# A change to a kernel

A Trainium2 kernel in raw Bass. Each change is traced through the code before it is run; then its result is given, and at the end why.

## The inputs

From the reference program:

~~~python
D_MODEL = 1024
BATCH = 1
SEQ = 256
DEPTH = 2
HEAD_DIM = 64
N_HEADS_DIFF = 4
N_HEADS_DIL = 6
N_HEADS_MOBA = 6
N_HEADS_MIX = N_HEADS_DIFF + N_HEADS_DIL + N_HEADS_MOBA
MIX_WIDTH = N_HEADS_MIX * HEAD_DIM
DIFF_HALF = HEAD_DIM // 2
ROPE_THETA = 500000.0
ROPE_FRACTION = 4
DILATED_PAIRS = ((128, 1), (512, 4), (2048, 16))
MOBA_BLOCK = 256
MOBA_TOPK = 3
MOBA_Q_CHUNK = 64
Q_BLOCK = 128
MEM_LEN = 256
N_HEADS_MEM = 4
MEM_WIDTH = N_HEADS_MEM * HEAD_DIM
D_FF = -(-(8 * D_MODEL) // (3 * 256)) * 256
EPS = 1e-6
kernel_name = "hymba_style_diff_dilated_moba_hybrid"
_drawn_inputs = setup_inputs
def setup_inputs(seed: int = 0) -> dict:
    key = jax.random.key(seed)
    ks = iter(jax.random.split(key, 40))
    def nrm(shape, scale):
        return jax.random.normal(next(ks), shape, dtype=jnp.float32) * scale
    def gain(shape):
        return 1.0 + nrm(shape, 0.02)
    L = DEPTH
    return {
        "x": nrm((BATCH, SEQ, D_MODEL), 1.0),
        "mem": nrm((BATCH, MEM_LEN, D_MODEL), 1.0),
        "positions": jnp.broadcast_to(jnp.arange(SEQ, dtype=jnp.int32)[None, :], (BATCH, SEQ)),
        "norm_mix": gain((L, D_MODEL)),
        "w_in": nrm((L, D_MODEL, 3 * MIX_WIDTH), D_MODEL ** -0.5),
        "qn_diff": gain((L, DIFF_HALF)),
        "kn_diff": gain((L, DIFF_HALF)),
        "lambda_q1": nrm((L, DIFF_HALF), 0.1),
        "lambda_k1": nrm((L, DIFF_HALF), 0.1),
        "lambda_q2": nrm((L, DIFF_HALF), 0.1),
        "lambda_k2": nrm((L, DIFF_HALF), 0.1),
        "subln_diff": gain((L, HEAD_DIM)),
        "qn_dil": gain((L, HEAD_DIM)),
        "kn_dil": gain((L, HEAD_DIM)),
        "qn_moba": gain((L, HEAD_DIM)),
        "kn_moba": gain((L, HEAD_DIM)),
        "w_out": nrm((L, MIX_WIDTH, D_MODEL), MIX_WIDTH ** -0.5),
        "norm_cross": gain((L, D_MODEL)),
        "norm_mem": gain((L, D_MODEL)),
        "w_mq": nrm((L, D_MODEL, MEM_WIDTH), D_MODEL ** -0.5),
        "w_mkv": nrm((L, D_MODEL, 2 * MEM_WIDTH), D_MODEL ** -0.5),
        "qn_mem": gain((L, HEAD_DIM)),
        "kn_mem": gain((L, HEAD_DIM)),
        "w_mo": nrm((L, MEM_WIDTH, D_MODEL), MEM_WIDTH ** -0.5),
        "norm_ffn": gain((L, D_MODEL)),
        "w_gate_up": nrm((L, D_MODEL, 2 * D_FF), D_MODEL ** -0.5),
        "w_down": nrm((L, D_FF, D_MODEL), D_FF ** -0.5),
    }
def setup_inputs(seed=0):
    import zlib
    import numpy as np
    out = dict(_drawn_inputs(seed))
    spreads = {}
    factors = {'norm_mix': 2.747,
     'qn_diff': 6.413,
     'kn_diff': 6.077,
     'lambda_q1': 8.0,
     'subln_diff': 4.376,
     'qn_dil': 8.0,
     'kn_dil': 8.0,
     'qn_moba': 8.0,
     'kn_moba': 8.0,
     'norm_cross': 8.0,
     'norm_mem': 8.0,
     'qn_mem': 8.0,
     'kn_mem': 8.0,
     'norm_ffn': 2.97}
    for name, (base, spread) in spreads.items():
        noise = np.random.default_rng([zlib.crc32(name.encode()), seed]).standard_normal(out[name].shape)
        drawn = base * np.exp(spread * noise) if base else spread * noise
        out[name] = __import__('jax').numpy.asarray(drawn.astype(out[name].dtype))
    for name, factor in factors.items():
        out[name] = (out[name] * factor).astype(out[name].dtype)
    return out
~~~

## The kernel

This version passes the check below. Parts that the changes do not touch are left out, as marked.

~~~python
import math
from contextlib import ExitStack
import numpy as np
import concourse.bass as bass
from concourse import mybir
P = 128
F32 = mybir.dt.float32
F32R = mybir.dt.float32r
I32 = mybir.dt.int32
ALU = mybir.AluOpType
ACT = mybir.ActivationFunctionType
AX_X = mybir.AxisListType.X
D = 1024
SEQ = 256
DEPTH = 2
HD = 64
HEADS = 16
DIFF, DIL, MOBA = 4, 6, 6
MEM_HEADS = 4
MEM_W = MEM_HEADS * HD
FF = 2816
EPS = 1e-6
THETA = 500000.0
T = SEQ // P
KC = D // P
HALF = KC // 2
NCHUNK = 3 * D // 512
FCH = FF // P
PAIRS = FCH // 2
RING = 3
U_QKV, U_MKV, U_OUT, U_MQ, U_MO, U_FFN = 0, 12, 14, 18, 20, 21
UNITS = U_FFN + 3 * PAIRS
FILLS = UNITS // RING
# ... lines 34 to 41 stand in the diff
DUOS = NS // 2
HEADS_OF = [(d,) if d < DIFF else (2 * d - DIFF, 2 * d - DIFF + 1) for d in range(DUOS)]
NEG = -1.0e30
GROUPS = 2 * DIFF + DIL + MOBA
ROT = ((2 * DIFF, 32, 4, 0, 0), (DIL + MOBA, 64, 8, DIFF * HD, 4))
# ... lines 47 to 49 left out
        self.sem, self.per_layer = sem, per_layer
    def at(self, layer, k):
        return layer * self.per_layer + k
def trunk(nc, x, mem, positions, w, gains, consts, out):
    with ExitStack() as ctx:
        def sb(name, shape, dt=F32):
            return ctx.enter_context(nc.sbuf_tensor(name, shape, dt))
        def signal(name, per_layer=1):
            return Signal(ctx.enter_context(nc.semaphore(name)), per_layer)
        raw = [sb(f"raw{s}", [P, 2048]) for s in range(RING)]
        whi = [sb(f"whi{s}", [P, 2048], F32R) for s in range(RING)]
        wlo = [sb(f"wlo{s}", [P, 2048], F32R) for s in range(RING)]
        xs = sb("xs", [P, T, D])
# ... lines 63 to 69 stand in the diff
        prob = [sq[:, 512 * b:512 * b + 512] for b in range(4)]
        probT_all = sb("probT", [P, 3 * 512])
        probT = [probT_all[:, 512 * b:512 * b + 512] for b in range(3)]
        kvm = sb("kvm", [P, T, 2 * MEM_W])
        kmT = sb("kmT", [P, 2, SEQ])
        qm = sb("qm", [P, T, MEM_W])
        qmT = sb("qmT", [P, 2, SEQ])
        om = sb("om", [P, T, MEM_W])
        ahi = [sb(f"ahi{b}", [P, SEQ], F32R) for b in range(2)]
        alo = [sb(f"alo{b}", [P, SEQ], F32R) for b in range(2)]
        gate_n = [qkv[:, 0, 256 * b:256 * b + 256] for b in range(2)]
        silu_g = [qkv[:, 0, 512 + 256 * b:768 + 256 * b] for b in range(2)]
        act_f = [qkv[:, 0, 1024 + 256 * b:1280 + 256 * b] for b in range(2)]
        rs_diag = qkv[:, 1, 0:SEQ]
        rs_row = qkv[:, 1, SEQ:2 * SEQ]
        m_probT = [qkv[:, 0, 512 * i:512 * i + 512] for i in range(4)]
        rope, rope_dve = (probT_all[:, 768 * e:768 * e + 768].rearrange("p (i n) -> p i n", i=4) for e in range(2))
        g_mix = sb("g_mix", [P, D])
# ... lines 88 to 90 left out
        ident = ident_sb[:]
# ... lines 92 to 95 left out
        g_sub, g_qm, g_km = (small[:, :, HD * i:HD * i + HD] for i in range(3))
# ... lines 97 to 112 left out
        mx = sb("mx", [P, NS, T])
        nm = sb("nm", [P, NS, T])
        zs = sb("zs", [P, NS, T])
        rz = sb("rz", [P, HEADS, T])
# ... lines 117 to 119 left out
        ps = ctx.enter_context(nc.psum_tensor("ps", [P, 8, 512], F32))
        def banks(a, b):
            return ps[:, a:b, :].rearrange("p b n -> p (b n)")
        def half_of(a, h):
            return a[:, 4 * h:4 * h + 4, :].rearrange("p k n -> p (k n)")
# ... lines 125 to 130 stand in the diff
        s_ident = signal("identity_loaded")
        s_freq = signal("frequencies_loaded")
        s_table = signal("table_loaded")
# ... lines 134 to 151 left out
        t0_done = signal("first_tile_summed", 3)
# ... lines 153 to 155 left out
        xn_ready = signal("xn_ready", 4 * X_BUILDS)
        t_ps = signal("t_ps", 4 * X_BUILDS)
        t_hi = signal("t_hi", 4 * X_BUILDS)
# ... lines 159 to 168 stand in the diff
        mq_sum = signal("mq_sum", 1)
        mq_out = signal("mq_out", T)
        sqr = signal("sqr", 4)
# ... lines 172 to 177 left out
        scores = signal("scores", DUOS)
        nmax = signal("nmax", NS)
        probs = signal("probs", NS)
        combined = signal("combined", DIFF)
        pT_ps = signal("pT_ps", HEADS)
        pT_act = signal("pT_act", HEADS // 2)
# ... lines 184 to 189 stand in the diff
        m_pT_act, m_pT_dve = signal("m_pT_act", 2), signal("m_pT_dve", 2)
        m_pT_ps, m_pv = (signal(n, 4) for n in ("m_pT_ps", "m_pv"))
        om_ready, omT_ps, om_hi, om_lo = (signal(n, T) for n in ("om_ready", "omT_ps", "om_hi", "om_lo"))
# ... lines 193 to 201 left out
        def rotary(y, rot, scratch):
            groups, width, half, col, tab = rot
            v = y[:, :, col:col + groups * width].rearrange("p t (g w) -> p t g w", w=width)
            x1, x2 = v[:, :, :, 0:half], v[:, :, :, half:2 * half]
            size = T * groups * half
            m = [scratch[:, i, 0:size].rearrange("p (t g f) -> p t g f", t=T, f=half) for i in range(4)]
# ... lines 208 to 212 left out
        def raw_level(layer, u, pair=0):
# ... lines 214 to 221 left out
        def used_before(layer, u, pair=0):
            return used[u % RING].at(layer, fill(u, pair))
        def used_after(layer, u, pair=0):
# ... lines 225 to 227 left out
        def _(sp):
# ... lines 229 to 276 left out
        def _(pool):
# ... lines 278 to 281 left out
            def link(ins):
                links[0] += 1
                ins.then_inc(pool_chain.sem, 1)
                pool.wait_ge(pool_chain.sem, links[0])
# ... lines 286 to 314 left out
            for layer in range(DEPTH):
# ... lines 316 to 318 left out
                pool.dma_start(xn[:], mem_rows).then_inc(mem_in.sem, 16)
# ... lines 320 to 327 left out
                for part in range(2):
# ... lines 329 to 335 left out
                    cols = sum(groups * width for groups, width, *_ in own)
# ... lines 337 to 367 left out
        def _(act):
            act.dma_start(g_mix[:], gains["norm_mix"][0:1, :].to_broadcast((P, D))).then_inc(s_gmix0.sem, 16)
            act.dma_start(ident, consts["ident"]).then_inc(s_ident.sem, 16)
            act.dma_start(freqs[:], consts["freqs"]).then_inc(s_freq.sem, 16)
            def split_hi(layer, u, pair=0, n=2048):
                s = u % RING
                act.wait_ge(raw_in[s].sem, raw_level(layer, u, pair))
                if layer or u >= RING:
                    act.wait_ge(used[s].sem, used_before(layer, u, pair))
                act.activation(whi[s][:, 0:n], raw[s][:, 0:n], ACT.Copy).then_inc(hi_done[s].sem, 1)
# ... lines 378 to 387 stand in the diff
                else:
                    act.wait_ge(x_new.sem, x_new.at(layer, 2 * n - 1 + t))
                ins = act.activation(sq[:, t * D:(t + 1) * D], xs[:, t, :], ACT.Square,
# ... lines 391 to 393 left out
            for layer in range(DEPTH):
                for t in range(T):
                    if layer == 0 and t == 1:
                        split_hi(0, 0)
# ... lines 398 to 400 left out
                    for q in (2 * t, 2 * t + 1):
                        x_hi(layer, X_MIX, q)
                if layer == 0:
                    split_hi(0, 1)
# ... lines 405 to 407 left out
                def chunk_out(c):
# ... lines 409 to 414 left out
                    ins.then_inc(proj_out.sem, 1)
                for c in range(NCHUNK - 1):
# ... lines 417 to 426 left out
                    if c < 4:
                        act.wait_ge(proj_out.sem, proj_out.at(layer, c + 1))
                        if c >= 2:
                            act.wait_ge(scaled.sem, scaled.at(layer, 1))
                        act.activation(sq[:].rearrange("p (t n) -> p t n", t=T)[:, :, 512 * (c % 2):512 * (c % 2) + 512],
                                       qkv[:, :, 512 * c:512 * c + 512], ACT.Square).then_inc(sqr.sem, 1)
# ... lines 433 to 445 left out
                for n, dst in enumerate((qT, kT)):
                    act.wait_ge(qkT_ps.sem, qkT_ps.at(layer, 2 * n + 1))
                    act.activation(half_of(dst, 0), banks(0, 2), ACT.Copy).then_inc(qkT_act.sem, 1)
                def exps(n):
                    act.wait_ge(nmax.sem, nmax.at(layer, n + 1))
                    for t, (a, b) in enumerate(((0, P), (P, 3 * P))):
                        ins = act.activation(prob[n % 4][:, a:b], prob[n % 4][:, a:b], ACT.Exp,
                                             bias=nm[:, n, t:t + 1], scale=-1.0,
                                             accum_out=zs[:, n, t:t + 1])
                    ins.then_inc(probs.sem, 1)
                def probT_out(m):
                    act.wait_ge(pT_ps.sem, pT_ps.at(layer, m + 1))
                    if m >= 3:
# ... lines 459 to 485 stand in the diff
                act.activation(kmT[:].rearrange("p j n -> p (j n)"), ps[:, 3, :], ACT.Copy)\
                    .then_inc(kmT_out.sem, 1)
                split_hi(layer, 19, n=4 * MEM_W)
                for q in range(2):
                    x_hi(layer, X_CROSS, q)
                squares_of_x(layer, 1, 0)
                split_hi(layer, 20)
                def query_out(t):
# ... lines 494 to 497 left out
                    act.activation(qm[:, t, :], ps[:, 4 + t, 0:MEM_W], ACT.Copy).then_inc(mq_out.sem, 1)
                def queryT_out(t):
                    act.wait_ge(qmT_ps.sem, qmT_ps.at(layer, t + 1))
                    act.activation(qmT[:, :, t * P:(t + 1) * P], ps[:, 6 + t, 0:SEQ].rearrange("p (j n) -> p j n", j=2),
                                   ACT.Copy).then_inc(qmT_out.sem, 1)
# ... lines 503 to 509 left out
                for i in range(4):
                    if i == 2:
                        for n in range(2):
                            act.wait_ge(m_pT_ps.sem, m_pT_ps.at(layer, n + 1))
                            act.activation(m_probT[n], ps[:, 4 + n, :], ACT.Copy).then_inc(m_pT_act.sem, 1)
# ... lines 515 to 556 left out
        def _(dve):
            links = [0]
            def link(ins):
                links[0] += 1
                ins.then_inc(dve_chain.sem, 1)
                dve.wait_ge(dve_chain.sem, links[0])
# ... lines 563 to 567 left out
            def rsqrt(n):
                v, h, y, t = (a[:, 0:n] for a in (nv, nh, ny, nt))
                dve.tensor_scalar(h, v, -0.5, None, ALU.mult)
                link(dve.tensor_scalar(y.bitcast(I32), v.bitcast(I32), -0.5, 1597463007.0, ALU.mult, ALU.add))
                for _ in range(3):
                    link(dve.tensor_tensor(t, y, h, ALU.mult))
                    link(dve.tensor_tensor(t, t, y, ALU.mult))
                    link(dve.scalar_tensor_tensor(y, t, 1.5, y, ALU.add, ALU.mult))
            def mean_eps(dst, sums, width):
                link(dve.tensor_scalar(dst, sums, 1.0 / width, EPS, ALU.mult, ALU.add))
            def roots_of_x(layer, n, norm):
                dve.wait_ge(ss_done.sem, ss_done.at(layer, norm + 1))
                mean_eps(nv[:, 0:T], ss[:], D)
                rsqrt(T)
                dve.tensor_copy(rs[:, n, :], ny[:, 0:T]).then_inc(rs_ready.sem, 1)
            def gain_x(gain, q):
                t, h = divmod(q, 2)
                cols = slice(512 * h, 512 * h + 512)
                dve.tensor_tensor(xn[:, t, cols], xs[:, t, cols], gain[:, cols], ALU.mult).then_inc(xn_ready.sem, 1)
            def x_lo(layer, b, q):
# ... lines 588 to 598 stand in the diff
                link(dve.tensor_tensor(squares, y, y, ALU.mult))
                link(dve.tensor_reduce(nh[:, 0:T * heads], squares, AX_X, ALU.add))
                mean_eps(nv[:, 0:T * heads], nh[:, 0:T * heads], HD)
                rsqrt(T * heads)
                return ny[:, 0:T * heads].rearrange("p (t h) -> p t h", t=T)
            def per_head(r, heads):
                return r.unsqueeze(3).to_broadcast((P, T, heads, HD))
            def every_head(gain, heads):
                return gain.unsqueeze(1).unsqueeze(1).to_broadcast((P, T, heads, HD))
            def add_to_x(layer, stage, t, unit, bank, scale=None):
                if t == 0:
                    dve.wait_ge(t0_done.sem, t0_done.at(layer, stage + 1))
                else:
                    dve.wait_ge(used[unit[0] % RING].sem, used_after(layer, *unit))
                for c in range(2):
                    cols = slice(512 * c, 512 * c + 512)
                    if scale is None:
# ... lines 616 to 646 left out
            for layer in range(DEPTH):
# ... lines 648 to 689 left out
                for c in range(NCHUNK):
# ... lines 691 to 706 left out
                    if c == 4:
                        dve.wait_ge(qkT_ps.sem, qkT_ps.at(layer, 2))
                        dve.tensor_copy(half_of(qT, 1), banks(2, 4)).then_inc(qkT_dve.sem, 1)
                dve.wait_ge(qkT_ps.sem, qkT_ps.at(layer, 4))
                dve.tensor_copy(half_of(kT, 1), banks(2, 4)).then_inc(qkT_dve.sem, 1)
                def mask_max(n):
                    head, _, rows = SOFTMAXES[n]
# ... lines 714 to 720 left out
                    for t, (a, b) in enumerate(((0, P), (P, 3 * P))):
                        ins = dve.tensor_tensor_reduce(prob[n % 4][:, a:b], ps[:, n % 2, a:b], masks[:, kind, a:b],
                                                       -float(rows) ** -0.5, -3.0 * NEG, ALU.add, ALU.min,
                                                       nm[:, n, t:t + 1])
                    ins.then_inc(nmax.sem, 1)
                def combine(h):
                    n = 2 * h
                    dve.wait_ge(probs.sem, probs.at(layer, n + 2))
                    link(dve.reciprocal(lam_z[:, 0, :], zs[:, n + 1, :]))
                    link(dve.scalar_tensor_tensor(lam_z[:, 1, :], lam_z[:, 0, :], neg_lam[:, layer:layer + 1],
                                                  zs[:, n, :], ALU.mult, ALU.mult))
                    p1, p2 = prob[n % 4], prob[(n + 1) % 4]
                    for t, (a, b) in enumerate(((0, P), (P, 3 * P))):
                        ins = dve.scalar_tensor_tensor(p1[:, a:b], p2[:, a:b], lam_z[:, 1, t:t + 1], p1[:, a:b],
                                                       ALU.mult, ALU.add)
                    ins.then_inc(combined.sem, 1)
                def probT_out(m):
                    dve.wait_ge(pT_ps.sem, pT_ps.at(layer, m + 1))
# ... lines 739 to 779 stand in the diff
                link(dve.tensor_tensor(y, y, per_head(r, MEM_HEADS), ALU.mult))
                dve.tensor_tensor(y, y, every_head(g_km[:, layer, :], MEM_HEADS), ALU.mult).then_inc(km_ready.sem, 1)
                dve.wait_ge(s_gain_x.sem, s_gain_x.at(layer, 16 * 2))
                for t in range(T):
                    add_to_x(layer, 0, t, (U_OUT + 3,), lambda t, c: (6, 4)[c] + t)
                    gain_tile(layer, 0, t, g_cross)
                    for q in (2 * t, 2 * t + 1):
                        x_lo(layer, X_CROSS, q)
                dve.wait_ge(ss_done.sem, ss_done.at(layer, 2))
                link(dve.tensor_scalar(var_x[:], ss[:], EPS / D, EPS * EPS, ALU.mult, ALU.add))
                def q_scale(t):
                    dve.wait_ge(mq_out.sem, mq_out.at(layer, t + 1))
                    link(dve.tensor_tensor(om[:, t, :], qm[:, t, :], qm[:, t, :], ALU.mult))
                    link(dve.tensor_reduce(nh[:, 0:4], om[:, t, :].rearrange("p (h d) -> p h d", d=HD), AX_X, ALU.add))
                    link(dve.tensor_scalar(nv[:, 0:4], nh[:, 0:4], 1.0 / HD, var_x[:, t:t + 1], ALU.mult, ALU.add))
                    rsqrt(4)
                    link(dve.tensor_scalar(qscale[:, t, :], ny[:, 0:4], float(HD) ** -0.5, None, ALU.mult))
                def mem_max(i):
# ... lines 798 to 801 left out
                    dve.scalar_tensor_tensor(nm[:, j:j + 3:2, t], mx[:, j:j + 3:2, t], -1.0,
                                             qscale[:, t, j:j + 3:2], ALU.mult, ALU.mult).then_inc(m_max.sem, 1)
# ... lines 804 to 814 left out
                def mem_lo(t):
                    dve.wait_ge(om_hi.sem, om_hi.at(layer, t + 1))
                    tok = slice(t * P, (t + 1) * P)
                    dve.tensor_tensor(tlo[:, 0:2, tok], ps[:, 6 + t, SEQ:2 * SEQ].rearrange("p (j n) -> p j n", j=2),
                                      thi[:, 0:2, tok].bitcast(F32), ALU.subtract).then_inc(om_lo.sem, 1)
# ... lines 820 to 840 left out
                dve.tensor_copy(rs_row, ps[:, 2, 0:SEQ]).then_inc(row_out.sem, 1)
                dve.wait_ge(row_out.sem, row_out.at(layer, 1))
                def gate_step(pair, b):
# ... lines 844 to 846 left out
                    dve.tensor_tensor(gate_n[b], ps[:, b, 0:256], rs_row, ALU.mult).then_inc(gate_done.sem, 1)
                def glu_step(pair, b):
                    f = pair * 2 + b
                    dve.wait_ge(silu_done.sem, silu_done.at(layer, f + 1))
                    dve.tensor_tensor(act_f[b], ps[:, b, 256:512], silu_g[b], ALU.mult).then_inc(glu.sem, 1)
# ... lines 852 to 880 left out
                for t in range(T):
                    add_to_x(layer, 2, t, (U_FFN + 2, PAIRS - 1), lambda t, c: 4 + 2 * c + t, rs[:, 1, :])
                    if layer + 1 < DEPTH:
                        if t == 0:
                            dve.wait_ge(s_gmix.sem, s_gmix.at(layer, 16))
                        else:
                            for q in range(2):
                                x_lo(layer + 1, X_MIX, q)
                        gain_tile(layer, 2, t, g_mix)
        @block.tensor
        def _(pe):
            def build_x(layer, b, q):
                t, h = divmod(q, 2)
                pe.wait_ge(xn_ready.sem, xn_ready.at(layer, 4 * b + q + 1))
                for k in range(4):
# ... lines 896 to 919 stand in the diff
                    for k in range(chunks):
                        for t in tiles:
                            for c in range(cols // n):
                                a = k * cols + c * n
                                ins = pe.matmul(acc(t, c), x_part[:, k0 + k, t * P:(t + 1) * P], w_part[s][:, a:a + n],
                                                start=first and k == 0 and part == 0,
                                                stop=last and k == chunks - 1 and part == 2)
                if done:
                    ins.then_inc(used[s].sem, 1)
                return ins
            pe.wait_ge(s_ident.sem, 16)
            for layer in range(DEPTH):
                for q in range(2):
                    build_x(layer, X_MIX, q)
                def transpose_qk(part, half, bank):
                    for j in range(4 * half, 4 * half + 4):
# ... lines 936 to 940 left out
                for c in range(NCHUNK):
                    if c >= 2:
                        pe.wait_ge(proj_out.sem, proj_out.at(layer, c - 1))
# ... lines 944 to 947 left out
                    def acc(t, _):
                        return ps[:, 4 + 2 * (c % 2) + t, :]
                    if c == 0:
                        if layer == 0:
                            for q in range(2, 4):
                                build_x(layer, X_MIX, q)
                            for h in range(2):
                                products(layer, U_QKV + h, range(T), acc, k0=4 * h, first=h == 0, last=h == 1,
                                         built=(t_hi, t_lo, 4 * X_MIX + 4))
                            continue
                        for t in range(T):
                            for h in range(2):
# ... lines 960 to 962 left out
                                products(layer, U_QKV + h, (t,), acc, k0=4 * h, first=h == 0, last=h == 1,
                                         built=(t_hi, t_lo, 4 * X_MIX + 2 * t + h + 1), done=t == 1)
                        continue
                    for h in range(2):
                        if c == 5 and h == 1:
# ... lines 968 to 971 left out
                            for half in range(2):
                                transpose_qk(1, half, 2 * half)
                            continue
                        products(layer, U_QKV + 2 * c + h, range(T), acc, k0=4 * h, first=h == 0, last=h == 1)
                def score(d):
                    if d:
                        pe.wait_ge(nmax.sem, nmax.at(layer, 2 * d))
# ... lines 979 to 983 left out
                    ins.then_inc(scores.sem, 1)
                def transpose_p(m):
                    n = 2 * m if m < DIFF else m + DIFF
# ... lines 987 to 993 stand in the diff
                        else:
                            pe.wait_ge(pT_act.sem, pT_act.at(layer, m // 2))
                    for b in range(3):
                        ins = pe.transpose(ps[:, 2 + m % 2, b * P:(b + 1) * P], prob[n % 4][:, b * P:(b + 1) * P], ident)
                    ins.then_inc(pT_ps.sem, 1)
                def weigh_v(m):
                    if m % 2:
# ... lines 1001 to 1016 stand in the diff
                    k, t = HALF + i // 2, i % 2
                    if i == 0:
                        pe.wait_ge(lo_done[s].sem, lo_done[s].at(layer, fill(u) + 1))
                    cols = slice((k % 4) * 512, (k % 4) * 512 + 512)
                    tok = slice(t * P, (t + 1) * P)
                    acc = ps[:, 6 + t, :]
                    pe.matmul(acc, thi[:, k, tok], whi[s][:, cols], start=False, stop=False)
                    pe.matmul(acc, thi[:, k, tok], wlo[s][:, cols], start=False, stop=False)
                    ins = pe.matmul(acc, tlo[:, k, tok], whi[s][:, cols], start=False, stop=(k == KC - 1))
                    if i == 7:
                        ins.then_inc(used[s].sem, 1)
                def mem_piece(i):
                    k, t = i // 2, i % 2
                    u = U_MKV + k // 4
                    s = u % RING
# ... lines 1032 to 1038 stand in the diff
                    pe.matmul(acc, thi[:, k, tok], whi[s][:, cols], start=(k == 0), stop=False)
                    pe.matmul(acc, thi[:, k, tok], wlo[s][:, cols], start=False, stop=False)
                    ins = pe.matmul(acc, tlo[:, k, tok], whi[s][:, cols], start=False, stop=(k == KC - 1))
# ... lines 1042 to 1047 stand in the diff
                    if d < DUOS:
                        score(d)
                    for i in range(QKV_PIECES[d], QKV_PIECES[d + 1]):
                        qkv_piece(i)
# ... lines 1052 to 1094 stand in the diff
                    ins.then_inc(sig.sem, 1)
                for t in range(T):
                    if t == 1:
# ... lines 1098 to 1102 left out
                    for h in range(2):
                        ins = products(layer, U_MQ + h, (t,), lambda t, _: ps[:, 4 + t, 0:MEM_W], k0=4 * h,
                                       first=h == 0, last=h == 1, done=False, cols=MEM_W,
                                       built=(t_hi, t_lo, 4 * X_CROSS + 2 * t + h + 1))
                        if t == 1:
                            ins.then_inc(used[(U_MQ + h) % RING].sem, 1)
                        elif h == 1:
# ... lines 1110 to 1157 left out
                products(layer, U_MO, (0,), mo_acc, chunks=2, first=True, last=True, done=False, cols=D,
                         built=(om_hi, om_lo, 1)).then_inc(t0_done.sem, 1)
# ... lines 1160 to 1162 left out
                def gate_up(pair, b):
# ... lines 1164 to 1167 left out
                    for j in range(2):
                        acc = ps[:, b, 256 * j:256 * j + 256]
# ... lines 1170 to 1179 left out
                def down(pair, b, first=False, last=False):
# ... lines 1181 to 1184 left out
                    for t in range(T):
                        for c in range(2):
                            a = b * D + c * 512
                            acc = ps[:, 4 + 2 * c + t, :]
                            tok = slice(t * P, (t + 1) * P)
                            pe.matmul(acc, ahi[b][:, tok], whi[s][:, a:a + 512], start=first, stop=False)
                            pe.matmul(acc, ahi[b][:, tok], wlo[s][:, a:a + 512], start=False, stop=False)
                            ins = pe.matmul(acc, alo[b][:, tok], whi[s][:, a:a + 512], start=False, stop=last)
                        if last and t == 0:
                            ins.then_inc(t0_done.sem, 1)
# ... lines 1195 to 1200 left out
                pe.matmul(ps[:, 2, 0:SEQ], ones[:], rs_diag, start=True, stop=True).then_inc(row_ps.sem, 1)
                gate_up(0, 1)
                down(0, 0, first=True)
                with pe.Fori(1, PAIRS) as i:
                    gate_up(i, 0)
                    down(i - 1, 1)
                    gate_up(i, 1)
# ... lines 1208 to 1221 stand in the diff
    return not isinstance(pair, int) or pair > 0
def lam_init(layer):
    return 0.8 - 0.6 * math.exp(-0.3 * layer)
def split_two_pi():
    parts, left = [], 2.0 * math.pi
    for bits in (5, 13, 21):
        c = math.floor(left * 2.0 ** bits) / 2.0 ** bits
        parts.append(c)
        left -= c
    return parts + [left]
TWO_PI = split_two_pi()
def mask_table():
    q = np.arange(SEQ)[:, None]
    k = np.arange(SEQ)[None, :]
# ... lines 1236 to 1244 left out
def freq_table():
    parts = [THETA ** (-np.arange(half, dtype=np.float32) / np.float32(half)) for half in (4, 8)]
# ... lines 1247 to 1250 left out
def kernel(**inputs):
# ... lines 1252 to 1259 left out
    def tiled(kind):
        parts = [np.tile(np.asarray(inputs[f"{kind}_{n}"]), (1, reps))
                 for n, reps in (("diff", 2 * DIFF), ("dil", DIL), ("moba", MOBA))]
        return np.concatenate(parts, axis=1)
# ... lines 1264 to 1277 left out
~~~

## The check

Each version is built for the chip and then run in the instruction-level simulator with its race detector on. The run must end, and the outputs must be finite and agree with the reference within bounds. A version can fail by a data race, a semaphore race, a deadlock, NaN or inf, wrong values, a read of memory that it has not written, or a refusal by the build. The simulator fills memory that was never written with NaN and refuses most reads of bytes that still belong to an earlier tile. The race detector takes semaphore waits and drains, with what follows from them, as order. Queue order serves between TensorE's matmuls and transposes, except in the row-tile case below; on another engine it does not order a compute instruction's write after an earlier compute instruction's read, whatever the distance. It also counts as data races, when nothing orders them, two engines on one PSUM bank and 32-partition quadrant, reads included; two matmuls from different row tiles of one tiling mode into one bank and quadrant; and two Pool instructions in which different Q7 cores both read or both write the same 16 partitions, the cores being counted from each operand's start partition. A wait on an engine's compute instruction covers its earlier compute instructions. Most reads of SBUF or PSUM bytes last written under another tensor's name are refused, padding included.

## Change 1, to the kernel above

~~~diff
--- before.py
+++ after.py
@@ -34,8 +34,7 @@
 assert UNITS % RING == 0 and U_FFN % RING == 0
 X_MIX, X_CROSS, X_FFN = range(3)
 X_BUILDS = 3
-B_MEM, B_HEADS = range(2)
-BUILDS = 2
+MEM_BANK = 6
 SOFTMAXES = [(h, (h % 2) * HD + a * 32, 32) for h in range(DIFF) for a in range(2)]
 SOFTMAXES += [(h, (h % 2) * HD, HD) for h in range(DIFF, HEADS)]
 NS = len(SOFTMAXES)
@@ -63,7 +62,10 @@
         xn = sb("xn", [P, T, D])
         thi = sb("thi", [P, KC, SEQ], F32R)
         tlo = sb("tlo", [P, KC, SEQ], F32R)
+        qkv_at = nc.sbuf_base
         qkv = sb("qkv", [P, T, 3 * D])
+        mhi = nc.alloc_sbuf_tensor_at("mhi", [P, KC, SEQ], F32R, offset=qkv_at)
+        mlo = nc.alloc_sbuf_tensor_at("mlo", [P, KC, SEQ], F32R, offset=qkv_at + 4 * 3 * D)
         qT = sb("qT", [P, KC, SEQ])
         kT = sb("kT", [P, KC, SEQ])
         sq = sb("sq", [P, T * D])
@@ -125,6 +127,8 @@
         def quarter(a, q):
             t, h = divmod(q, 2)
             return a[:, 4 * h:4 * h + 4, t * P:(t + 1) * P]
+        def duo_out(d):
+            return ps[:, 4 + d % 2, SEQ:2 * SEQ]
         def bank_as_chunks(b):
             return ps[:, b, :].rearrange("p (k n) -> p k n", k=4)
         s_x = [signal(f"x_loaded{t}") for t in range(T)]
@@ -159,10 +163,10 @@
         t_lo = signal("t_lo", 4 * X_BUILDS)
         xm_scaled = signal("xm_scaled", 1)
         xm_ready = signal("xm_ready", 1)
-        heads_ready = signal("heads_ready", 2)
-        h_ps = signal("h_ps", 2 * BUILDS)
-        h_hi = signal("h_hi", 2 * BUILDS)
-        h_lo = signal("h_lo", 2 * BUILDS)
+        heads_ready = signal("heads_ready", 1)
+        h_ps = signal("h_ps", 2)
+        h_hi = signal("h_hi", 2)
+        h_lo = signal("h_lo", 2)
         proj_out = signal("proj_out", NCHUNK)
         mkv_out = signal("mkv_out", 1)
         km_ready = signal("km_ready", 1)
@@ -184,6 +188,10 @@
         pT_dve = signal("pT_dve", HEADS // 2)
         pv = signal("pv", HEADS)
         o_read = signal("o_read", 1)
+        normed = signal("normed", DUOS - DIFF)
+        diffT_ps, diff_hi, diff_lo = (signal(n, 1) for n in ("diffT_ps", "diff_hi", "diff_lo"))
+        mix_hi = signal("mix_hi", DUOS - DIFF)
+        mix_lo = signal("mix_lo", DUOS - DIFF)
         kmT_ps, kmT_out = signal("kmT_ps", 1), signal("kmT_out", 1)
         qmT_ps, qmT_out = signal("qmT_ps", T), signal("qmT_out", T)
         m_scores, m_max, m_probs = (signal(n, 4) for n in ("m_scores", "m_max", "m_probs"))
@@ -378,10 +386,9 @@
             def x_hi(layer, b, q):
                 act.wait_ge(t_ps.sem, t_ps.at(layer, 4 * b + q + 1))
                 act.activation(quarter(thi, q), bank_as_chunks(X_BANKS[b][q]), ACT.Copy).then_inc(t_hi.sem, 1)
-            def half_hi(layer, b, h):
-                act.wait_ge(h_ps.sem, h_ps.at(layer, 2 * b + h + 1))
-                bank = H_BANKS[b][h]
-                act.activation(half_of(thi, h), banks(bank, bank + 2), ACT.Copy).then_inc(h_hi.sem, 1)
+            def half_hi(layer, h):
+                act.wait_ge(h_ps.sem, h_ps.at(layer, h + 1))
+                act.activation(half_of(thi, h), banks(MEM_BANK, MEM_BANK + 2), ACT.Copy).then_inc(h_hi.sem, 1)
             def squares_of_x(layer, n, t):
                 if layer == 0 and n == 0:
                     act.wait_ge(s_x[t].sem, 16)
@@ -459,27 +466,34 @@
                         act.wait_ge(pv.sem, pv.at(layer, m - 2))
                     act.activation(probT[m % 3][:, 0:384], ps[:, 2 + m % 2, 0:384], ACT.Copy)\
                         .then_inc(pT_act.sem, 1)
-                for d in range(DUOS + 1):
+                def mix_out(d):
+                    act.wait_ge(pv.sem, pv.at(layer, HEADS_OF[d][-1] + 1))
+                    act.activation(mhi[:, HEADS_OF[d][0] // 2, :], duo_out(d), ACT.Copy).then_inc(mix_hi.sem, 1)
+                for d in range(DUOS + 2):
                     if d < DUOS:
                         exps(2 * d)
                         exps(2 * d + 1)
                     if d in MEM_AT:
-                        half_hi(layer, B_MEM, MEM_AT.index(d))
+                        half_hi(layer, MEM_AT.index(d))
+                    if d == DIFF_T_AT:
+                        act.wait_ge(diffT_ps.sem, diffT_ps.at(layer, 1))
+                        act.activation(mhi[:, 0:2, :], ps[:, 4:6, 0:SEQ], ACT.Copy).then_inc(diff_hi.sem, 1)
                     if d == V_OUT_AT:
                         chunk_out(NCHUNK - 1)
-                    if d >= 1:
+                    if 1 <= d <= DUOS:
                         for m in HEADS_OF[d - 1]:
                             if m % 2 == 0:
                                 probT_out(m)
+                    if DIFF + 2 <= d:
+                        mix_out(d - 2)
                     if d == DUOS:
                         act.wait_ge(used[(U_MKV + 1) % RING].sem, used_after(layer, U_MKV + 1))
                         act.activation(kvm[:], ps[:, 6:8, :], ACT.Copy).then_inc(mkv_out.sem, 1)
                     if d in (0, V_OUT_AT):
                         split_hi(layer, 13 if d == 0 else 14)
-                half_hi(layer, B_HEADS, 0)
-                split_hi(layer, 15)
+                    if d == DUOS:
+                        split_hi(layer, 15)
                 split_hi(layer, 16)
-                half_hi(layer, B_HEADS, 1)
                 split_hi(layer, 17)
                 split_hi(layer, 18, n=4 * MEM_W)
                 act.wait_ge(kmT_ps.sem, kmT_ps.at(layer, 1))
@@ -588,11 +602,10 @@
                 dve.wait_ge(t_hi.sem, t_hi.at(layer, 4 * b + q + 1))
                 dve.tensor_tensor(quarter(tlo, q), bank_as_chunks(X_BANKS[b][q]), quarter(thi, q).bitcast(F32),
                                   ALU.subtract).then_inc(t_lo.sem, 1)
-            def half_lo(layer, b, h):
-                dve.wait_ge(h_hi.sem, h_hi.at(layer, 2 * b + h + 1))
-                bank = H_BANKS[b][h]
-                dve.tensor_tensor(half_of(tlo, h), banks(bank, bank + 2), half_of(thi, h).bitcast(F32), ALU.subtract)\
-                   .then_inc(h_lo.sem, 1)
+            def half_lo(layer, h):
+                dve.wait_ge(h_hi.sem, h_hi.at(layer, h + 1))
+                dve.tensor_tensor(half_of(tlo, h), banks(MEM_BANK, MEM_BANK + 2), half_of(thi, h).bitcast(F32),
+                                  ALU.subtract).then_inc(h_lo.sem, 1)
             def by_head(a, heads):
                 return a.rearrange("p t (h d) -> p t h d", h=heads)
             def head_roots(y, squares, heads):
@@ -739,41 +752,51 @@
                     if m >= 3:
                         dve.wait_ge(pv.sem, pv.at(layer, m - 2))
                     dve.tensor_copy(probT[m % 3][:, 0:384], ps[:, 2 + m % 2, 0:384]).then_inc(pT_dve.sem, 1)
-                def heads_out(half):
-                    dve.wait_ge(pv.sem, pv.at(layer, 8 * half + 8))
-                    dve.wait_ge(probs.sem, probs.at(layer, 12 if half == 0 else NS))
-                    r = rz[:, 8 * half:8 * half + 8, :]
-                    if half == 0:
-                        dve.reciprocal(r[:, 0:4, :], zs[:, 0:8:2, :])
-                        link(dve.reciprocal(r[:, 4:8, :], zs[:, 8:12, :]))
-                    else:
-                        link(dve.reciprocal(r, zs[:, 12:20, :]))
-                    return dve.tensor_tensor(by_head(xn[:, :, 512 * half:512 * half + 512], 8), by_head(ps[:, 4:6, :], 8),
-                                             per_head(r.rearrange("p h t -> p t h"), 8), ALU.mult)
-                for d in range(DUOS + 1):
+                def normalise(d):
+                    dve.wait_ge(probs.sem, probs.at(layer, 2 * d + 2))
+                    link(dve.reciprocal(rz[:, 0:2, :], zs[:, 2 * d:2 * d + 2, :]))
+                    for i in range(2):
+                        for t, (a, b) in enumerate(((0, P), (P, 3 * P))):
+                            p = prob[(2 * d + i) % 4][:, a:b]
+                            ins = dve.tensor_scalar(p, p, rz[:, i, t:t + 1], None, ALU.mult)
+                    ins.then_inc(normed.sem, 1)
+                def diff_heads_out():
+                    dve.wait_ge(pv.sem, pv.at(layer, DIFF))
+                    dve.wait_ge(probs.sem, probs.at(layer, 2 * DIFF))
+                    link(dve.reciprocal(rz[:, 4:4 + DIFF, :], zs[:, 0:2 * DIFF:2, :]))
+                    y = by_head(xn[:, :, 0:DIFF * HD], DIFF)
+                    link(dve.tensor_tensor(y, by_head(ps[:, 4:6, 0:DIFF * HD], DIFF),
+                                           per_head(rz[:, 4:4 + DIFF, :].rearrange("p h t -> p t h"), DIFF), ALU.mult))
+                    r = head_roots(y, by_head(om[:], DIFF), DIFF)
+                    link(dve.tensor_tensor(y, y, per_head(r, DIFF), ALU.mult))
+                    dve.tensor_tensor(y, y, every_head(g_sub[:, layer, :], DIFF), ALU.mult).then_inc(heads_ready.sem, 1)
+                def mix_lo_out(d):
+                    dve.wait_ge(mix_hi.sem, mix_hi.at(layer, d - DIFF + 1))
+                    j = HEADS_OF[d][0] // 2
+                    dve.tensor_tensor(mlo[:, j, :], duo_out(d), mhi[:, j, :].bitcast(F32), ALU.subtract)\
+                       .then_inc(mix_lo.sem, 1)
+                for d in range(DUOS + 2):
                     if d < DUOS:
                         mask_max(2 * d)
                         mask_max(2 * d + 1)
                     if 1 <= d <= DIFF:
                         combine(d - 1)
-                    if d == HALF_AT:
-                        heads_out(0).then_inc(o_read.sem, 1)
+                    elif DIFF < d <= DUOS:
+                        normalise(d - 1)
                     if d in MEM_AT:
-                        half_lo(layer, B_MEM, MEM_AT.index(d))
-                    if d >= 1:
+                        half_lo(layer, MEM_AT.index(d))
+                    if d == DIFF_T_AT:
+                        dve.wait_ge(diff_hi.sem, diff_hi.at(layer, 1))
+                        dve.tensor_tensor(mlo[:, 0:2, :], ps[:, 4:6, 0:SEQ], mhi[:, 0:2, :].bitcast(F32), ALU.subtract)\
+                           .then_inc(diff_lo.sem, 1)
+                    if 1 <= d <= DUOS:
                         for m in HEADS_OF[d - 1]:
                             if m % 2:
                                 probT_out(m)
-                    if d == HALF_AT:
-                        dve.wait_ge(o_read.sem, o_read.at(layer, 1))
-                        y = by_head(xn[:, :, 0:DIFF * HD], DIFF)
-                        r = head_roots(y, by_head(om[:], DIFF), DIFF)
-                        link(dve.tensor_tensor(y, y, per_head(r, DIFF), ALU.mult))
-                        dve.tensor_tensor(y, y, every_head(g_sub[:, layer, :], DIFF), ALU.mult)\
-                           .then_inc(heads_ready.sem, 1)
-                half_lo(layer, B_HEADS, 0)
-                heads_out(1).then_inc(heads_ready.sem, 1)
-                half_lo(layer, B_HEADS, 1)
+                    if DIFF + 2 <= d:
+                        mix_lo_out(d - 2)
+                    if d == DIFF_OUT_AT:
+                        diff_heads_out()
                 dve.wait_ge(mkv_out.sem, mkv_out.at(layer, 1))
                 y = by_head(kvm[:, :, 0:MEM_W], MEM_HEADS)
                 r = head_roots(y, by_head(om[:], MEM_HEADS), MEM_HEADS)
@@ -896,24 +919,26 @@
                     ins = pe.transpose(ps[:, X_BANKS[b][q], k * P:(k + 1) * P],
                                        xn[:, t, (4 * h + k) * P:(4 * h + k + 1) * P], ident)
                 ins.then_inc(t_ps.sem, 1)
-            def build_half(layer, b, h):
+            def build_half(layer, h):
                 for k in range(4):
                     for t in range(T):
                         a = k * SEQ + t * P
-                        ins = pe.transpose(ps[:, H_BANKS[b][h] + a // 512, a % 512:a % 512 + P],
+                        ins = pe.transpose(ps[:, MEM_BANK + a // 512, a % 512:a % 512 + P],
                                            xn[:, t, (4 * h + k) * P:(4 * h + k + 1) * P], ident)
                 ins.then_inc(h_ps.sem, 1)
-            def products(layer, u, tiles, acc, chunks=4, k0=0, first=False, last=False, built=None, done=True, cols=512):
+            def products(layer, u, tiles, acc, chunks=4, k0=0, first=False, last=False, built=None, done=True, cols=512,
+                         halves=(thi, tlo)):
                 s = u % RING
                 pe.wait_ge(hi_done[s].sem, hi_done[s].at(layer, fill(u) + 1))
                 n = min(cols, 512)
                 if built is not None:
                     pe.wait_ge(built[0].sem, built[0].at(layer, built[2]))
-                parts = [(thi, whi), (thi, wlo), (tlo, whi)]
+                x_hi, x_lo = halves
+                parts = [(x_hi, whi), (x_hi, wlo), (x_lo, whi)]
                 if layer == 0 and u < 2:
-                    parts = [(thi, whi), (tlo, whi), (thi, wlo)]
+                    parts = [(x_hi, whi), (x_lo, whi), (x_hi, wlo)]
                 for part, (x_part, w_part) in enumerate(parts):
-                    if x_part is tlo and built is not None:
+                    if x_part is x_lo and built is not None:
                         pe.wait_ge(built[1].sem, built[1].at(layer, built[2]))
                     if w_part is wlo:
                         pe.wait_ge(lo_done[s].sem, lo_done[s].at(layer, fill(u) + 1))
@@ -987,7 +1012,7 @@
                     if m < DIFF:
                         pe.wait_ge(combined.sem, combined.at(layer, m + 1))
                     else:
-                        pe.wait_ge(probs.sem, probs.at(layer, n + 1))
+                        pe.wait_ge(normed.sem, normed.at(layer, n // 2 - DIFF + 1))
                     if m >= 2:
                         if m % 2:
                             pe.wait_ge(pT_dve.sem, pT_dve.at(layer, m // 2))
@@ -1001,16 +1026,30 @@
                         pe.wait_ge(pT_dve.sem, pT_dve.at(layer, m // 2 + 1))
                     else:
                         pe.wait_ge(pT_act.sem, pT_act.at(layer, m // 2 + 1))
-                    if m == 8:
-                        pe.wait_ge(o_read.sem, o_read.at(layer, 1))
-                        pe.wait_ge(proj_out.sem, proj_out.at(layer, NCHUNK))
                     p = probT[m % 3]
-                    a = (m % 8) * HD
+                    a = m * HD
                     v = qkv[:, :, 2 * D + m * HD:2 * D + (m + 1) * HD]
                     pe.matmul(ps[:, 4, a:a + HD], p[:, 0:P], v[:, 0, :], start=True, stop=True)
                     pe.matmul(ps[:, 5, a:a + HD], p[:, P:2 * P], v[:, 0, :], start=True, stop=False)
                     pe.matmul(ps[:, 5, a:a + HD], p[:, 2 * P:3 * P], v[:, 1, :], start=False, stop=True)\
                       .then_inc(pv.sem, 1)
+                def weigh_v_duo(d):
+                    m = HEADS_OF[d][0]
+                    pe.wait_ge(pT_act.sem, pT_act.at(layer, m // 2 + 1))
+                    pe.wait_ge(pT_dve.sem, pT_dve.at(layer, m // 2 + 1))
+                    if m == 8:
+                        pe.wait_ge(proj_out.sem, proj_out.at(layer, NCHUNK))
+                    if d >= DIFF + 2:
+                        pe.wait_ge(mix_lo.sem, mix_lo.at(layer, d - DIFF - 1))
+                    out = duo_out(d)
+                    for key, a, b in ((0, 0, 2 * P), (1, P, 2 * P)):
+                        for i in range(2):
+                            h = m + i
+                            v = qkv[:, key, 2 * D + h * HD:2 * D + (h + 1) * HD]
+                            p = probT[h % 3][:, key * 2 * P:key * 2 * P + b - a]
+                            ins = pe.matmul(out[i * HD:(i + 1) * HD, a:b], v, p, start=key == 0, stop=key == 1)
+                            if key == 1:
+                                ins.then_inc(pv.sem, 1)
                 def qkv_piece(i):
                     u = U_MKV - 1
                     s = u % RING
@@ -1032,7 +1071,7 @@
                     if i % 8 == 0:
                         pe.wait_ge(lo_done[s].sem, lo_done[s].at(layer, fill(u) + 1))
                     if i == 0:
-                        pe.wait_ge(h_lo.sem, h_lo.at(layer, 2 * B_MEM + 2))
+                        pe.wait_ge(h_lo.sem, h_lo.at(layer, 2))
                     cols = slice((k % 4) * 512, (k % 4) * 512 + 512)
                     tok = slice(t * P, (t + 1) * P)
                     acc = ps[:, 6 + t, :]
@@ -1042,6 +1081,8 @@
                     if i % 8 == 7:
                         ins.then_inc(used[s].sem, 1)
                 pe.wait_ge(qkT_act.sem, qkT_act.at(layer, 2))
+                def out_acc(c):
+                    return lambda t, _: ps[:, (6, 4)[c] + t, :]
                 for d in range(DUOS + 2):
                     if d == HALF_DUO:
                         pe.wait_ge(qkT_dve.sem, qkT_dve.at(layer, 2))
@@ -1052,43 +1093,45 @@
                     if d == MEM_AT[0]:
                         pe.wait_ge(xm_ready.sem, xm_ready.at(layer, 1))
                         pe.wait_ge(proj_out.sem, proj_out.at(layer, NCHUNK))
-                        build_half(layer, B_MEM, 0)
+                        build_half(layer, 0)
                     if d == MEM_AT[1]:
-                        pe.wait_ge(h_lo.sem, h_lo.at(layer, 2 * B_MEM + 1))
-                        build_half(layer, B_MEM, 1)
+                        pe.wait_ge(h_lo.sem, h_lo.at(layer, 1))
+                        build_half(layer, 1)
                     for i in range(MEM_PIECES[d], MEM_PIECES[d + 1]):
                         mem_piece(i)
-                    if d == DUOS:
+                    if d == DIFF_T_AT:
                         pe.wait_ge(heads_ready.sem, heads_ready.at(layer, 1))
-                        pe.wait_ge(nmax.sem, nmax.at(layer, NS))
-                        build_half(layer, B_HEADS, 0)
+                        for j in range(2):
+                            for t in range(T):
+                                ins = pe.transpose(ps[:, 4 + j, t * P:(t + 1) * P], xn[:, t, j * P:(j + 1) * P], ident)
+                        ins.then_inc(diffT_ps.sem, 1)
                     if 1 <= d <= DUOS:
                         for m in HEADS_OF[d - 1]:
                             transpose_p(m)
-                    if d >= 2:
-                        for m in HEADS_OF[d - 2]:
-                            weigh_v(m)
-                def out_acc(c):
-                    return lambda t, _: ps[:, (6, 4)[c] + t, :]
-                pe.wait_ge(mkv_out.sem, mkv_out.at(layer, 1))
-                products(layer, U_OUT, range(T), out_acc(0), first=True, built=(h_hi, h_lo, 2 * B_HEADS + 1))
-                pe.wait_ge(heads_ready.sem, heads_ready.at(layer, 2))
-                pe.wait_ge(pT_dve.sem, pT_dve.at(layer, HEADS // 2))
-                build_half(layer, B_HEADS, 1)
-                products(layer, U_OUT + 1, range(T), out_acc(1), first=True)
-                products(layer, U_OUT + 2, (0,), out_acc(0), k0=4, last=True, built=(h_hi, h_lo, 2 * B_HEADS + 2),
-                         done=False)
-                products(layer, U_OUT + 3, (0,), out_acc(1), k0=4, last=True, done=False).then_inc(t0_done.sem, 1)
+                    if d == DUOS + 1:
+                        pe.wait_ge(diff_lo.sem, diff_lo.at(layer, 1))
+                        pe.wait_ge(mkv_out.sem, mkv_out.at(layer, 1))
+                        pe.wait_ge(mix_lo.sem, mix_lo.at(layer, 2))
+                        products(layer, U_OUT, range(T), out_acc(0), first=True, halves=(mhi, mlo))
+                    if d - 2 >= DIFF:
+                        weigh_v_duo(d - 2)
+                    elif d >= 2:
+                        weigh_v(d - 2)
+                pe.wait_ge(mix_lo.sem, mix_lo.at(layer, DUOS - DIFF))
+                products(layer, U_OUT + 1, range(T), out_acc(1), first=True, halves=(mhi, mlo))
+                products(layer, U_OUT + 2, (0,), out_acc(0), k0=4, last=True, done=False, halves=(mhi, mlo))
+                products(layer, U_OUT + 3, (0,), out_acc(1), k0=4, last=True, done=False, halves=(mhi, mlo))\
+                    .then_inc(t0_done.sem, 1)
                 pe.wait_ge(km_ready.sem, km_ready.at(layer, 1))
                 for j in range(2):
                     for t in range(T):
                         a = j * SEQ + t * P
                         ins = pe.transpose(ps[:, 3, a:a + P], kvm[:, t, j * P:(j + 1) * P], ident)
                 ins.then_inc(kmT_ps.sem, 1)
-                products(layer, U_OUT + 2, (1,), out_acc(0), k0=4, last=True)
+                products(layer, U_OUT + 2, (1,), out_acc(0), k0=4, last=True, halves=(mhi, mlo))
                 for q in range(2):
                     build_x(layer, X_CROSS, q)
-                products(layer, U_OUT + 3, (1,), out_acc(1), k0=4, last=True)
+                products(layer, U_OUT + 3, (1,), out_acc(1), k0=4, last=True, halves=(mhi, mlo))
                 def transpose_pair(src, t, bank, col, sig):
                     for j in range(2):
                         ins = pe.transpose(ps[:, bank, col + j * P:col + (j + 1) * P], src[:, t, j * P:(j + 1) * P], ident)
@@ -1208,14 +1251,13 @@
                     down(i, 0)
                 down(PAIRS - 1, 1, last=True)
 X_BANKS = {X_MIX: (0, 1, 2, 3), X_CROSS: (0, 1, 2, 3), X_FFN: (6, 7, 4, 5)}
-H_BANKS = {B_MEM: (6, 6), B_HEADS: (0, 2)}
 QKV_PIECES = [min(4 * d, 8) for d in range(DUOS + 3)]
 V_OUT_AT = 2
 MEM_AT = (3, 4)
 MEM_PIECES = [min(max(3 * (d - 5), 0), 16) for d in range(DUOS + 3)]
 POOL_LO = (10, 12, 13)
 HALF_DUO = DIFF + (8 - DIFF) // 2
-HALF_AT = HALF_DUO + 2
+DIFF_OUT_AT, DIFF_T_AT = DIFF + 2, DIFF + 4
 N_SMALL = 3 * HD + 4 * 32
 N_TABLE = 6 * P
 def not_first(pair):
~~~

### Trace

1. Hunks in order.
- `B_MEM`, `B_HEADS`, `BUILDS` go; `MEM_BANK = 6`.
- `mhi`, `mlo` [P,8,256] F32R are aliased onto `qkv` at `qkv_at` and `qkv_at + 12288`.
- `duo_out(d)` = bank `4 + d % 2`, columns 256:512.
- `heads_ready` counts 1 per layer; `h_ps/h_hi/h_lo` count 2.
- New signals: `normed`, `mix_hi`, `mix_lo` (6 per layer), `diffT_ps`, `diff_hi`, `diff_lo` (1).
- ACT `half_hi` reads banks 6-7 only.
- ACT loop runs to d=11, with `mix_out`, a `diff` copy at d=8 and `split_hi(15)` at d=10.
- DVE `half_lo` reads banks 6-7.
- DVE gains `normalise`, `diff_heads_out`, `mix_lo_out`; `heads_out` and `o_read` go.
- PE `build_half` writes banks 6-7; `products` takes `halves`.
- `transpose_p` waits on `normed`.
- `weigh_v` loses its m==8 waits; `weigh_v_duo` is new.
- `mem_piece` waits `h_lo` 2.
- PE loop: diff transposes at d=8, `U_OUT` inside the loop at d=11, later products on `mhi/mlo`.
- `DIFF_OUT_AT, DIFF_T_AT` = 6, 8.

2. Constants. NS = 8 + 12 = 20 and DUOS = 10. `HEADS_OF[d]` is (d,) for d<4, then (4,5) at d=4 up to (14,15) at d=9. `pv` counts 4 + 12 = 16 = HEADS. `normed` (DVE d=5..10), `mix_hi` and `mix_lo` (d=6..11) each count 6. All match their declarations.

3. Aliasing in bytes. A `qkv` row of tile 0 spans 0..12288, with q and k in 0..8192 and v in 8192..12288. `mhi` takes 8192 bytes from 0, the q,k columns of tile 0. `mlo` takes 12288..20480, the q,k columns of tile 1. V is untouched.
Are q,k dead when `mhi` is first written? `mix_out(4)` waits `pv` 6, a TensorE instruction that follows the q/k transposes, so that wait covers them.
All chunks are written before `U_OUT` reads them: 0-1 by the diff path, j = 2..7 by duos 4..9.
Of the printed later users, `m_probT`, `gate_n`, `act_f` and `rs_row` are written under `qkv` before they are read. The writer of `rs_diag` is left out.

4. PSUM banks 4 and 5, by PE step.
- `weigh_v(0..3)` at d=2..5 writes columns 0:256 of banks 4 and 5.
- `weigh_v_duo(4)` at d=6 writes bank 4, 256:512.
- `weigh_v_duo(5)` at d=7 writes bank 5.
- Diff transposes at d=8 write columns 0:256 of banks 4 and 5.
- `weigh_v_duo(6)` at d=8 writes bank 4.
- Duos 7, 8, 9 at d=9, 10, 11 write banks 5, 4, 5.

The Trainium skill, page "PSUM — Partial Sum Buffer", states that two engines on one bank and quadrant collide even on disjoint columns, reads included. All these operands span 128 partitions, so each pair needs an order.

5. DVE `diff_heads_out` (d=6) reads `ps[:, 4:6, 0:DIFF * HD]` after `pv` 4 and `probs` 8. Is it ordered against `weigh_v_duo(4)` into bank 4?
- The duo waits `pT_act` 3 and `pT_dve` 3. `m == 8` is false (m=4) and `d >= DIFF + 2` is false.
- `pT_dve` 3 is `probT_out(5)`, after heads 1 and 3. DVE issues it at d=5, over `HEADS_OF[4]`, which is before `diff_heads_out` at the end of d=6.
- So PE's wait does not reach the read.

6. The other direction: does DVE learn of `pv` 6 before the read? DVE d=6 runs `mask_max(12)`, `mask_max(13)`, `normalise(5)`, `probT_out(7)`, `mix_lo_out(4)`, then `diff_heads_out`. `mix_lo_out(4)` waits `mix_hi` 1, which ACT raises after `pv.at(layer, 6)`. The write of duo 4 and ACT's read of bank 4 both precede DVE's read. Bank 4 is closed by `dve.wait_ge(mix_hi.sem, ...)`.

7. Bank 5 against the same read. `weigh_v_duo(5)` at PE d=7 writes `ps[:, 5, 256:512]`. Its waits:
- `pT_act` 4 and `pT_dve` 4 (m=6). `pT_dve` 4 is `probT_out(7)`, DVE d=6, before `diff_heads_out`.
- `m == 8` is false, and `5 >= 6` is false, so there is no `mix_lo` wait.

Earlier PE waits at d=7:
- `score(7)` waits `nmax` 14, which is `mask_max(13)`, DVE d=6, before the read.
- `transpose_p(8)` and `transpose_p(9)` run over `HEADS_OF[6]`. For m=8, n = 12 and the wait is `normed` 12//2 − 4 + 1 = 3. For m=9, n = 13 gives 3 as well.
- `normed` 3 is `normalise(6)`, issued at DVE d=7, after `diff_heads_out` at the end of d=6.

A wait on an engine's compute instruction covers its earlier compute instructions, and `transpose_p` precedes `weigh_v_duo(5)` in PE's step. The suspicion closes on that `normed` wait.

8. Diff transposes at PE d=8 into banks 4 and 5 wait `heads_ready` 1, the end of DVE d=6. That covers DVE's reads and `mix_lo_out(4)`, and through it ACT's `mix_out(4)`.
Readers of duo 5 in bank 5 are ACT `mix_out(5)` (ACT d=7, after `pv` 8) and DVE `mix_lo_out(5)` (end of DVE d=7, after `mix_hi` 2). Do the transposes wait for them? PE's waits in d=8 before the transposes:
- `score(8)` waits `nmax` 16, which is `mask_max(15)`, the start of DVE d=7, before `mix_lo_out(5)`.
- `MEM_PIECES` gives 6..9 at d=8. Piece 8 waits `lo_done` for unit 13. Unit 13 is in `POOL_LO`, and those lines are left out. ACT's `split_hi(13)` was at d=0, so nothing printed ties this wait to ACT or DVE d=7.
- `heads_ready` 1 is DVE d=6.

From PE d=7 the latest knowledge is `normed` 3, which is in DVE d=7 but before `mix_lo_out(5)`. It follows `probs` 14, ACT's `exps(13)` at d=6, which is before `mix_out(5)`. `pT_act` 4 is also ACT d=6.
Conversely, `mix_out(5)` waits only `pv` 8, issued before the transposes. ACT's earlier waits in d=7 are `nmax` 16 and `pT_ps` 9, which come from PE d=7 at the latest. DVE d=7 waits `scores` 8, `pT_ps` 10, `pv` 7 and `mix_hi` 2, none from PE d=8.
So PE's write to `ps[:, 5, 0:256]` is unordered against two reads of `ps[:, 5, 256:512]` in the same bank and quadrants. This is a PSUM bank conflict.

9. `weigh_v_duo(6)` at PE d=8 writes bank 4 after `mix_lo` 1, `pT_act` 5, `pT_dve` 5 and `normed` 4, all from ACT or DVE d=7 or early d=8. ACT's copy of `ps[:, 4:6, 0:SEQ]` waits only `diffT_ps` 1. `normalise(7)` precedes DVE's diff subtract, and `pT_act` 5 is `probT_out(8)` at ACT d=7.
One path remains: `transpose_p(11)` waits `pT_dve` 5 and `transpose_p(10)` waits `pT_act` 5, with the same reach. However, duo 6 has m=8, so it also waits at m//2+1 = 5, which adds nothing.
Nothing orders the diff copy against duo 6, so this is a second conflict on bank 4.

10. Deadlock.
- `transpose_p` over `HEADS_OF[d-1]` needs `normalise(d-1)` at DVE d, which follows `mask_max(2d)` and needs `score(d)`, issued earlier in the same PE step.
- `mix_out(d-2)` needs `weigh_v_duo(d-2)` at PE d, which needs copies from step d−1.
- At d=11 `U_OUT` needs `hi_done` for unit 14 (ACT d=2) and `mkv_out` (ACT d=10).
- `split_hi(15)` waits on slot 0's user, unit 12, finished by piece 7.
No cycle shows among these waits.

11. Operands and values. The duo matmul has v [128,64] stationary and 256 or 128 moving columns. Outputs start at partitions 0 and 64, in different quadrants, so the two `start` flags leave each other's bits alone. Both are in one row tile. `probT` blocks (t0,k0), (t1,k0), (t1,k1) map to columns 0:256 and 128:256 as required. Whether the builder accepts `nc.sbuf_base` and the aliased allocation is not settled by the printed lines, and the Trainium skill does not say.

12. Forecast. No certain build refusal appears. The first fault is step 8: the diff transposes into bank 5 are unordered with `mix_out(5)` and `mix_lo_out(5)`. Step 9 follows on bank 4. Both are missing orders on every schedule in layer 0, so the race detector should report a data race.

Verdict before the run: it fails with a data race (chance of passing: 5 in 100).

### Result

The version failed with a data race.

~~~text
PsumBankConflict: PSUM bank conflict (core 0): PE WRITE(ps) and the earlier Activation READ(ps) both use PSUM bank 5, partitions 0-31, and nothing orders them: the earlier instruction is Activation instruction #91 and engine PE is only synchronized with Activation instructions through #85.
Prior Instruction I-616 : ACT Activation wait:S[pv]>=8 out=[dt.float32r@mhi_49_set+768:[[2048, 128], [1, 256]]] in=[dt.float32@ps_set+2816:[[4096, 128], [1, 256]], 0, 1, 0] func=ActivationFunctionType.Copy  update:S[mix_hi]++1
Current Instruction I-3053 :  PE Matmult out=[dt.float32@ps_set+2560:[[4096, 128], [1, 128]]] in=[dt.float32@ident_sb_set:[[128, 128], [1, 128]], dt.float32@xn_set+128:[[2048, 128], [1, 128]]] start_tensor_calc=True stop_tensor_calc=True is_transpose=True tile_size=(128, 128) tile_position=(0, 0) 
~~~

## Trying a fix

Step 8 found this fault. Activation #91 is `mix_out(5)`: it waits `pv` 8 and reads `ps+2816`. PE, synchronized through #85, writes `ps+2560` by the j=1 diff transpose. PE needs `mix_lo` 2 before the transposes. Step 9's bank 4 slip needs `diff_lo` 1 before duo 6.

~~~diff
--- before.py
+++ after.py
@@ -1039,4 +1039,5 @@
                     pe.wait_ge(pT_dve.sem, pT_dve.at(layer, m // 2 + 1))
                     if m == 8:
+                        pe.wait_ge(diff_lo.sem, diff_lo.at(layer, 1))
                         pe.wait_ge(proj_out.sem, proj_out.at(layer, NCHUNK))
                     if d >= DIFF + 2:
@@ -1102,4 +1103,5 @@
                     if d == DIFF_T_AT:
                         pe.wait_ge(heads_ready.sem, heads_ready.at(layer, 1))
+                        pe.wait_ge(mix_lo.sem, mix_lo.at(layer, 2))
                         for j in range(2):
                             for t in range(T):
~~~

`mix_lo` 2 follows both readers of duo 5 and needs only PE work through d=7. `diff_lo` 1 follows both diff readers; DVE raises it before its d=8 `probT_out`, so no printed cycle arises. Duo 6 then also puts `mix_out(6)` after the diff subtract. No count or space changes. The remaining risk is a later fault around the `qkv` alias or in left-out lines, so passing is likely but not certain. Chance of passing: 79 in 100.

The patched version passed the check.

The run confirms that the two waits suffice in the simulator with its race detector; the patched version was not run on a chip. No run tested either wait alone, so that the wait for bank 4 is needed rests on the waits read in step 9, not on a message. By the code both add an order that was missing. For bank 5, moving the transposes below the `transpose_p` calls at d=8 would put them after `normed` 4 (not run).

## Why change 1 failed

The rule is that two engines on one bank and quadrant need an order, even on disjoint columns. The check states it, and so does the Trainium skill, page "PSUM — Partial Sum Buffer". Before the change `heads_out` was the reader of banks 4 and 5 in this loop, and `weigh_v` waited `o_read` 1 at m == 8 before reusing them.

By that page, an overlap on a chip raises `PSUM_COLLISION` and can corrupt the read; whether the two overlap in time is not run.

The trace in hindsight. Step 8 decided it and named the reported pair.

False steps:
- Step 1, "`o_read` go": only its uses go; the signal stays declared.
- Step 8, "`MEM_PIECES` gives 6..9 at d=8": `MEM_PIECES[8]` = 9 and `MEM_PIECES[9]` = 12, so pieces 9 to 11 run. Piece 8 and its `lo_done` wait belong to d=7.
- Step 9, "all from ACT or DVE d=7 or early d=8": `mix_lo` 1 is `mix_lo_out(4)`, DVE d=6.
- Step 4, "All these operands span 128 partitions": each matmul of `weigh_v_duo` writes 64, `out[i * HD:(i + 1) * HD, a:b]`. The two heads together cover all four quadrants, so the need for an order stands.
- Step 8, the lists of waits at d=7 are short: ACT's `probT_out(8)` also waits `pv` 6, and DVE's `normalise(6)` waits `probs` 14. Neither comes from PE d=8, so the conclusion stands.

Step 8 rested on left-out lines for the waits of `mask_max` ("`scores` 8") and for `POOL_LO`; the message shows that none reaches #91. The doubt of step 11 is settled, since the build accepted the aliased allocation. No run reported the conflict of step 9; the patched version orders it by the `diff_lo` wait at m == 8.

To carry over. When a change packs a second result into the free columns of a PSUM bank, list every engine's access to that bank step by step. Check that any two accesses from different engines to one bank and quadrant are ordered, by a wait or by a chain of waits, in one direction or the other, whichever columns they use and whether they read or write.
